# A change to a kernel

A Trainium2 kernel in raw Bass. Each change is traced through the code before it is run; then its result is given, and at the end why.

## The inputs

From the reference program:

~~~python
D_MODEL = 1024
BATCH = 1
SEQ = 2048
DEPTH = 1
DEC_BATCH = 8
DEC_SEQ = 8
PAST_LEN = 4096
PAGE_SIZE = 128
N_MIXERS = 4
W_GRP = D_MODEL // N_MIXERS
D_IN = 9 * W_GRP
LRU_HEADS = 4
LRU_HD = W_GRP // LRU_HEADS
LRU_CONV = 4
LRU_C = 8.0
SCONV_W = 3
S5_CH = 16
S5_GROUPS = W_GRP // S5_CH
S5_STATE = 64
ATT_HEADS = 4
HEAD_DIM = W_GRP // ATT_HEADS
PATTERNS = ((128, 1), (512, 4), (2048, 16))
MAX_WINDOW = 2048
Q_BLK = 128
REL_BUCKETS = 32
REL_MAX_DIST = 2048
N_GROUPS = 4
EXP_PER_GROUP = 8
N_EXPERTS = N_GROUPS * EXP_PER_GROUP
TOP_K = 2
D_EXPERT = 512
MOE_BLK = 128
EPS = 1e-6
NEG = -1e30
kernel_name = 'hybrid_parallel_groups_decode_step'
~~~

The reference program's inputs, by name, type and shape:

~~~text
x_prompt: float32 [1, 2048, 1024]
x_sample: float32 [8, 8, 1024]
c_prompt: float32 [1, 1024]
c_sample: float32 [8, 1024]
state_lru_h: float32 [1, 8, 256]
state_lru_conv: float32 [1, 8, 3, 256]
state_sconv: float32 [1, 8, 2, 256]
state_s5_re: float32 [1, 8, 16, 64]
state_s5_im: float32 [1, 8, 16, 64]
cache_win_k: float32 [1, 8, 2048, 4, 64]
cache_win_v: float32 [1, 8, 2048, 4, 64]
rel_bias: float32 [32, 4]
mod_w: float32 [1, 1024, 6144]
mod_b: float32 [1, 6144]
norm_mix: float32 [1, 1024]
norm_ffn: float32 [1, 1024]
w_in: float32 [1, 1024, 2304]
lru_conv_w: float32 [1, 4, 256]
lru_conv_b: float32 [1, 256]
lru_wa: float32 [1, 4, 64, 64]
lru_ba: float32 [1, 256]
lru_wx: float32 [1, 4, 64, 64]
lru_bx: float32 [1, 256]
lru_lambda: float32 [1, 256]
sconv_w: float32 [1, 3, 256]
s5_log_dt: float32 [1, 16]
s5_a_re: float32 [1, 16, 64]
s5_a_im: float32 [1, 16, 64]
s5_b_re: float32 [1, 16, 64, 16]
s5_b_im: float32 [1, 16, 64, 16]
s5_c_re: float32 [1, 16, 16, 64]
s5_c_im: float32 [1, 16, 16, 64]
s5_d: float32 [1, 256]
s5_glu_w: float32 [1, 256, 512]
s5_glu_b: float32 [1, 512]
q_norm: float32 [1, 64]
k_norm: float32 [1, 64]
out_norm: float32 [1, 1024]
w_out: float32 [1, 1024, 1024]
router_g_w: float32 [1, 1024, 4]
router_g_b: float32 [1, 4]
router_e_w: float32 [1, 1024, 32]
router_e_b: float32 [1, 32]
moe_w_gate: float32 [1, 32, 1024, 512]
moe_w_up: float32 [1, 32, 1024, 512]
moe_w_down: float32 [1, 32, 512, 1024]
~~~

## The kernel

This version passes the check below. Parts that the changes do not touch are left out, as marked.

~~~python
from contextlib import ExitStack
import numpy as np
import concourse.bass as bass
from concourse import mybir
F32 = mybir.dt.float32
I32 = mybir.dt.int32
ALU = mybir.AluOpType
ACT = mybir.ActivationFunctionType
AX = mybir.AxisListType
P = 128
D = 1024
KT = D // P
TP = 2048
NB, NS = 8, 8
T = TP + NB * NS
W = 256
NT = -(-T // P)
# ... lines 18 to 22 left out
NC = NCP + NB
GH = 8
# ... lines 25 to 44 left out
HB = 64
RUNB = T // 128 + 1
NBLK = 32 * RUNB + 1
LOW, HIGH = slice(0, HB), slice(HB, P)
# ... lines 49 to 66 left out
def ring_plan(schedule, tiles):
    base, n = {}, 0
    for step in schedule:
        base[step] = n
        n += tiles.get(step[0], 0)
    return base
def build(nc, A, O):
    with ExitStack() as ctx:
        sems = {}
        def S(name):
            name = AGAIN.get(name, name)
            if name not in sems:
                sems[name] = ctx.enter_context(nc.semaphore(name))
            return sems[name]
        def linker(eng, name):
            count = [0]
            def link(ins):
                count[0] += 1
                ins.then_inc(S(name), 1)
                eng.wait_ge(S(name), count[0])
            return link
        arena = ctx.enter_context(nc.sbuf_tensor("arena", [P, 53200], F32))
        top = [0]
        def take(n, at=None):
            if at is None:
                at = top[0]
                top[0] += n
            assert at + n <= 53200, (at, n)
            return arena[:, at:at + n]
        bank = [ctx.enter_context(nc.psum_tensor(f"bank{i}", [P, 512], F32)) for i in range(8)]
# ... lines 97 to 107 left out
        lg = take(NT * 36).rearrange("p (i n) -> p i n", i=NT)
        zero = lg.rearrange("p i n -> p (i n)")[:, 0:512]
        s5_at = top[0]
# ... lines 111 to 115 left out
        ff_at = top[0]
        ff = take(GH * 9 * 16).rearrange("p (g d c) -> p g d c", g=GH, d=9)
        toep = take(GH * P).rearrange("p (g m) -> p g m", g=GH)
        emat_at = top[0]
        emat = take(GH * P).rearrange("p (g m) -> p g m", g=GH)
        emat2 = take(GH * P).rearrange("p (g m) -> p g m", g=GH)
        hfin_at = top[0]
# ... lines 123 to 125 left out
        h_at = top[0]
        hT = take(KT * T).rearrange("p (k t) -> p k t", k=KT)
        w_at = top[0]
        wz = take(3 * 1024).rearrange("p (n k m) -> p n k m", n=3, k=KT)
        zst = take(2 * T).rearrange("p (n t) -> p n t", n=2)
        m_at = top[0]
        BW = 2144
        buf = [take(BW) for _ in range(9)]
        m_end = top[0]
# ... lines 135 to 137 left out
        v_at = top[0]
# ... lines 139 to 147 left out
        top[0] = s5_at + 3072
        grow = take(3072).rearrange("p (n d) -> p n d", n=3)
        ts = take(2056, s5_at + 3072)
        mw = take(48).rearrange("p (n h) -> p n h", n=12)
# ... lines 152 to 155 left out
        assert top[0] <= h_at
        top[0] = h_at
# ... lines 158 to 160 left out
        kc_at = top[0]
# ... lines 162 to 165 left out
        vc_at = top[0]
        xt = take(2 * 1024).rearrange("p (n d) -> p n d", n=2)
        x1 = take(2 * 1024).rearrange("p (n d) -> p n d", n=2)
        h2 = take(2 * 1024).rearrange("p (n d) -> p n d", n=2)
        h2T = take(2 * 1024).rearrange("p (n k t) -> p n k t", n=2, k=KT)
        vc = take(2 * 2560, vc_at).rearrange("p (n k c) -> p n k c", n=2, k=10)
        vn = take(512, vc_at + 5120).rearrange("p (b c) -> p b c", b=2)
# ... lines 173 to 178 stand in the diff
        nrow = take(1024)
        assert top[0] <= m_at
        top[0] = m_at
# ... lines 182 to 184 left out
        grow_s = take(3072, m_at).rearrange("p (n d) -> p n d", n=3)
# ... lines 186 to 189 left out
        assert top[0] <= 53200
# ... lines 191 to 193 left out
        top[0] = rt_at
        tri = take(P)
        io32 = take(32)
        oh1, oh2, em, tt, R = (take(P).rearrange("p (i e) -> p i e", i=4) for _ in range(5))
# ... lines 198 to 202 left out
        pay = take(NT * 8).bitcast(I32).rearrange("p (i k w) -> p i k w", i=NT, k=2)
        payf = take(NT * 8, top[0] - NT * 8).rearrange("p (i k w) -> p i k w", i=NT, k=2)
        slot = take(24).rearrange("p (n i k) -> p n i k", n=3, k=2)
        rowi = take(NT * 2).bitcast(I32).rearrange("p (i k) -> p i k", k=2)
# ... lines 207 to 210 left out
        assert top[0] <= kc_at
# ... lines 212 to 215 left out
        yb = take(2 * 1024, vc_at + 6144).rearrange("p (s d) -> p s d", s=2)
# ... lines 217 to 219 left out
        top[0] = s5_at
# ... lines 221 to 223 left out
        hh = take(512)
# ... lines 225 to 230 left out
        cur_at = top[0]
# ... lines 232 to 234 left out
        assert top[0] <= h_at
# ... lines 236 to 259 left out
        att_d = dram("att_d", (2, TP, 264))
# ... lines 261 to 266 left out
        def tile(i):
            return ([("qkv", i)] if i < NT else []) + ([("qkn", i - 1)] if 1 <= i <= NT else []) + ([("qkt", i - 2)] if i >= 2 else [])
        SCHEDULE = [("mod",), ("norm1",), *(("z", i, c) for c in range(3) for i in range(2)), ("modp", 0),
# ... lines 270 to 280 left out
        BLOCKS = []
        for c in range(4):
            for n in range(4 * c, 4 * c + 4):
                k0 = max(n - 1, 0)
                BLOCKS.append((0, c, slice(n * QB, (n + 1) * QB), slice(k0 * QB, (n + 1) * QB), range(k0, n + 1)))
            for r in range(4):
                BLOCKS.append((1, c, slice(r + 4 * QB * c, r + 4 * (QB * (c + 1) - 1) + 1, 4),
                               slice(r, r + 4 * (QB * (c + 1) - 1) + 1, 4), range(4 * r, 4 * r + c + 1)))
        NU = 4 * len(BLOCKS)
        def unit(u):
            pair = [("au", u), ("au", u + 1)] if u % 2 == 0 else []
            return [(f, n) for f, n in [("ao", u - 3), *pair, ("at", u - 1), ("ap", u - 2)] if 0 <= n < NU]
        VPART = ((0, 4), (4, 8), (8, 11))
        def sample(u):
            out = []
            if u in (28, 56):
                out.append(("so", u // 28 - 1))
            hf, n = divmod(u, 28)
            if hf < 2:
                for f, first in (("sS", 3), ("sV", 18)):
                    for p in range(2):
                        if 0 <= n - first - 6 * p < 3:
                            out.append((f, 2 * hf + p, n - first - 6 * p))
                if n == 13:
                    out += [("sB", hf), ("sE", hf)]
                if 15 <= n < 18:
                    out.append(("sT", hf, n - 15))
            return out
        def tiles(i, j):
            out = [[("pe", i - 1, 1), ("x", i - 1), ("m1", i + 1)],
# ... lines 311 to 314 left out
                   [("mo", i + 1)],
# ... lines 316 to 326 stand in the diff
                out.append(("pre",))
# ... lines 328 to 335 left out
        ROUTE.setdefault((NT + 1, 2), []).extend([("w1",)] + [(f, 4) for f in RSTEPS] + [("ut",)])
        FIRST_ROW = 48
        for u in range(FIRST_ROW + 8 * (NT + 4)):
            i, j = divmod(u - FIRST_ROW, 8)
            SCHEDULE += unit(u) + sample(u) + (tiles(i - 2, j) if i >= 0 else [])
        B7 = {s: n for n, s in enumerate(s for s in SCHEDULE if s[0] in ("mo", "t", "l", "rk"))}
        SCHEDULE += [("moe",)]
        def batch(b):
            return range(4 * b, min(4 * b + 4, NT))
        ZN = {s[1:]: n for n, s in enumerate(s for s in SCHEDULE if s[0] == "z")}
        TILES = {"A": 10, "s5prep": 4, "s5a": 4, "s5b": 5, "s5c": 8, "outA": 5, "outB": 5, "outC": 5, "glu": 10, "qkt": 1, "tab": 7}
        base = ring_plan(SCHEDULE, TILES)
# ... lines 348 to 367 left out
        def barrier(eng):
# ... lines 369 to 377 left out
                    eng.sem_inc(S("second_part"), 1)
# ... lines 379 to 384 stand in the diff
            for name, before, n in signals:
# ... lines 386 to 402 left out
        def _(sp):
# ... lines 404 to 469 left out
            def qkt(step, i):
                r, t0 = rows(i), i * P
# ... lines 472 to 475 left out
            def bar(step, n):
                if n == 1:
                    for q in range(3):
                        sp.wait_ge(S(f"st_k{q}"), 16 * len(range(q, NT, 3)))
                    sp.wait_ge(S("st_qkT"), 16 * NT)
# ... lines 481 to 505 left out
            def ldq(step, c):
# ... lines 507 to 509 left out
                sp.wait_ge(S("st_qkT"), 16 * min(4 * c + 4, NT))
# ... lines 511 to 517 left out
            def att_out(step, u):
                if u % 4 == 3:
# ... lines 520 to 523 left out
                    sp.dma_start(dst, ost[:, bk % 2]).then_inc(S(f"st_att{bk % 2}"), 16)
            def smp_out(step, hf):
# ... lines 526 to 537 stand in the diff
                    sp.wait_ge(S("st_smp"), 32)
                    for b in range(NB):
# ... lines 540 to 551 stand in the diff
                    sp.wait_ge(S("x1_ready"), i - 1)
                sp.dma_start(xt[0:r, i % 2], A["x"][t0:t0 + r]).then_inc(S(f"ld_xt{i % 2}"), 16)
            def sample_rows(out, c, done):
                rows_of = mod_d[1:9, c * D:(c + 1) * D]
# ... lines 556 to 567 stand in the diff
            def weights_of(e, free):
                s = e % 2
# ... lines 570 to 574 left out
            def pre(step):
                sp.wait_ge(S("att_s"), NU)
                sp.wait_ge(S("att_pv"), NU)
                weights_of(0, None)
            def stored(step):
# ... lines 580 to 584 left out
                sp.wait_ge(S("b7_free"), B7["l", NT - 1] + 1)
                weights_of(1, None)
                sp.dma_start(grow_s[0:64, 0], O["y"][TP:T]).then_inc(S("ld_fin"), 16)
                sample_rows(grow_s[0:64, 1], 5, "ld_fin")
# ... lines 589 to 595 left out
            run({"mod": mod, "modp": modp, "z": z, "wq": wq, "qkv": qkv, "qkt": qkt, "tabl": tabl, "tabs": tab, "ldq": ldq, "bar": bar,
                 "ao": att_out, "so": smp_out, "ma": row_att, "mx": row_in, "xt": row_x, "st": row_out, "grow": grows,
                 "pre": pre, "w1": stored, "moe": moe})
        @block.gpsimd
        def _(pool):
# ... lines 601 to 612 left out
            def load_xa(j):
                xa = ztile(XA, j)
                pool.dma_start(buf[5][:, 3:3 + TP], xa[:, 0:TP]).then_inc(S("ld_lru"), 16)
                pool.dma_start(buf[5][:, 3 + TP:3 + TP + 88].rearrange("p (b s) -> p b s", b=NB)[:, :, 3:11],
                               xa[:, TP:T].rearrange("p (b s) -> p b s", b=NB)).then_inc(S("ld_lru"), 16)
            def load_ga(j):
                pool.dma_start(buf[6][:, 0:T], ztile(GA, j)).then_inc(S("ld_ga"), 16)
            def gluo(step):
                pool.wait_ge(S("mx_full"), base["glu", 1] + 10)
                load_xa(0)
                load_ga(0)
            def conv(step, j):
                rows, st = slice(j * P, j * P + P), stage_a(j)
# ... lines 626 to 630 left out
                pool.dma_start(O["p_lru_conv"][rows], st[:, 9:12]).then_inc(S("st_mix"), 16)
                pool.dma_start(O["s_lru_conv"][rows], st[:, 12:36].rearrange("p (b s) -> p b s", b=NB)).then_inc(S("st_mix"), 16)
# ... lines 633 to 636 left out
            def scan(step, j):
                rows, st = slice(j * P, j * P + P), stage_a(j)
                pool.wait_ge(S("lru_h"), j + 1)
                pool.dma_start(O["p_lru_h"][rows], st[:, 0:1], allow_slow_non_contiguous=True).then_inc(S("st_mix"), 16)
                pool.dma_start(O["s_lru_h"][rows], st[:, 1:9]).then_inc(S("st_mix"), 16)
# ... lines 642 to 645 left out
            def sconv(step, j):
                rows, st = slice(j * P, j * P + P), stage_b(j)
# ... lines 648 to 650 left out
                pool.dma_start(O["p_sconv"][rows], st[:, 0:2]).then_inc(S("st_mix"), 16)
                pool.dma_start(O["s_sconv"][rows], st[:, 2:18].rearrange("p (b s) -> p b s", b=NB)).then_inc(S("st_mix"), 16)
# ... lines 653 to 655 left out
            def outA(step):
                pool.wait_ge(S("mx_full"), base["outA",] + 5)
# ... lines 658 to 674 left out
            def s5_out(step, j):
                pool.wait_ge(S("s5_y"), j + 1)
                pool.wait_ge(S("s5_fin"), j + 1)
                yb = buf[7 + j][:, 0:GH * NC].rearrange("p (g n) -> p g n", g=GH)
                yd = y5_d[j].rearrange("(g c) (s n) -> s c g n", c=SC, s=CL)
                for s in range(CL):
                    pool.dma_start(yd[s], yb[16 * s:16 * s + 16]).then_inc(S("st_y5"), 16)
# ... lines 682 to 701 left out
            def smp(step):
# ... lines 703 to 712 left out
                def values(b):
# ... lines 714 to 716 left out
                    pool.dma_start(vn[0:8, b % 2], O["v"][TP + 8 * b:TP + 8 * b + 8]).then_inc(S(f"ld_vc{b % 2}"), 16)
# ... lines 718 to 722 left out
                pool.dma_start(nrow, A["nffn"].broadcast_to([P, D])).then_inc(S("ld_rows"), 16)
# ... lines 724 to 727 left out
                for q, c in enumerate((2, 4, 3)):
                    pool.dma_start(grow[:, q], mod_d[0:1, c * D:(c + 1) * D].broadcast_to([P, D])).then_inc(S("ld_rows"), 16)
            def rinit(step):
                pool.wait_ge(S("att_pT"), NU)
                pool.wait_ge(S("att_pv"), NU)
                link(pool.memset(dflt, 0))
                link(pool.iota(dflt[:, :, 1], pattern=[[0, NBLK - 1]], base=T, channel_multiplier=1))
# ... lines 735 to 745 stand in the diff
                link(pool.affine_select(out=tri, in_=tri, compare_op=ALU.is_gt, fill=0.0, base=0, pattern=[[1, P]], channel_multiplier=-1))
                pool.sem_inc(S("route_const"), 1)
            def scatter(step, b):
                if b == 0:
                    pool.wait_ge(S("st_dflt"), 32)
# ... lines 751 to 757 stand in the diff
            def moe(step):
# ... lines 759 to 771 left out
                def add(n, s):
# ... lines 773 to 783 left out
                    pool.indirect_dma_start(out=O["y"], out_offset=bass.IndirectOffsetOnAxis(ap=sidx[:, s:s + 1], axis=0),
                                            in_=yb[:, s], in_offset=None, compute_op=ALU.add).then_inc(S("acc"), 16)
# ... lines 786 to 794 left out
                pool.wait_ge(S("st_tok"), 16 * 2 * NT)
# ... lines 796 to 812 left out
                pool.dma_start(grow_s[0:64, 2], O["y"][T + P:T + P + 64]).then_inc(S("ld_sums"), 16)
                pool.wait_ge(S("y_fin"), 1)
                pool.dma_start(O["y"][TP:T], grow_s[0:64, 2]).then_inc(S("st_fin"), 16)
# ... lines 816 to 819 left out
        def _(act):
# ... lines 821 to 825 left out
            def s5par(step):
# ... lines 827 to 831 left out
                link(act.activation(s5p[:, 13], s5p[:, 4], ACT.Exp, scale=float(CL)))
# ... lines 833 to 836 left out
            def norm1(step):
# ... lines 838 to 845 left out
                def rstd(*cs):
                    for c in cs:
                        t0, w = CHUNKS[c]
                        act.wait_ge(S("norm1_mm"), c + 1)
                        link(act.activation(rst1[:, t0:t0 + w], bank[SUMB[c]][:, 0:w], ACT.Ln, bias=eps_c, scale=1.0 / D))
                    t = slice(CHUNKS[cs[0]][0], CHUNKS[cs[-1]][0] + CHUNKS[cs[-1]][1])
                    link(act.activation(rst1[:, t], rst1[:, t], ACT.Exp, scale=-0.5))
                    act.sem_inc(S("norm1_rstd"), len(cs))
                def affine(c):
# ... lines 855 to 857 left out
                    for k in range(AFK):
                        link(act.activation(hT[:, k, t0:t0 + w], hT[:, k, t0:t0 + w], ACT.Identity,
                                            bias=modT[:, k, 0:1], scale=1.0))
# ... lines 861 to 918 left out
            def s5_out(step, j):
                for g in range(GH):
                    n = base[step] + g
# ... lines 922 to 930 left out
            def glu(step, h):
                for m in (2 * h, 2 * h + 1):
                    for c, (t0, w) in enumerate(CHUNKS):
                        n = base[step] + 5 * (m % 2) + c
# ... lines 935 to 945 left out
            def out(step):
                act.wait_ge(S("mixer_done"), done_before(step[0]))
                for c, (t0, w) in enumerate(CHUNKS):
                    n = base[step] + c
                    act.wait_ge(S("mx_full"), n + 1)
                    link(act.activation(buf[2][:, t0:t0 + w], mx(n)[:, 0:w], ACT.Ln, bias=eps_c, scale=1.0 / W))
                    act.sem_inc(S(f"mx_free{n % RB}"), 1)
                link(act.activation(buf[2][:, 0:T], buf[2][:, 0:T], ACT.Exp, scale=-0.5))
                act.sem_inc(S("out_rstd"), 1)
            def qkv(step, i):
                r, t0 = rows(i), i * P
# ... lines 957 to 966 left out
            def qkn(step, i):
                r = rows(i)
# ... lines 969 to 971 left out
            def qkt(step, i):
                r = rows(i)
                n = base[step]
# ... lines 975 to 985 left out
            def tab(step):
                for c in range(7):
                    w = min(512, L1 + L2 + L3 - 512 * c)
                    n = base[step] + c
# ... lines 990 to 999 left out
            def att_turned(step, u):
                if u % 2:
                    w = 128 * len(BLOCKS[u // 4][4])
                    act.wait_ge(S("att_pT"), u + 1)
                    if u >= 4:
                        act.wait_ge(S("att_pv"), u - 3)
# ... lines 1006 to 1011 left out
            def smp_turned(step, hf, q):
# ... lines 1013 to 1015 left out
                if q == 2:
# ... lines 1017 to 1033 stand in the diff
                for k in range(2):
                    link(act.activation(odt[:, i % 2, k, 0:r], bank[7][:, k * P:k * P + r], ACT.Copy, scale=V("out_norm", 6 + k)))
# ... lines 1036 to 1042 stand in the diff
                    act.wait_ge(S("b7_full"), B7["t", i - 2, 1] + 1)
# ... lines 1044 to 1061 stand in the diff
            def gate_exp(step, b):
# ... lines 1063 to 1076 left out
            def moe(step):
# ... lines 1078 to 1081 left out
                def silu(n):
# ... lines 1083 to 1089 left out
                    with act.Else():
                        ready()
                        act.activation(gs[LOW], bank[2][HIGH, :], ACT.Silu).then_inc(S("silu"), 1)
                def out(n, s):
# ... lines 1094 to 1097 left out
                    with act.If(entry(act, two, n) > 0):
                        ready()
                        act.copy(yb[:, s, 512:1024], bank[5][:, :]).then_inc(S("yA"), 1)
                    with act.Else():
                        ready()
                        act.copy(yb[LOW, s, 512:1024], bank[5][HIGH, :]).then_inc(S("yA"), 1)
                def scale(n, s):
# ... lines 1105 to 1107 left out
                    act.activation(fac, g2p, ACT.Identity, bias=curf[:, s, 1:2], scale=curf[:, s, 0:1]).then_inc(S("fac_ready"), 1)
                def body(it):
                    last = isinstance(it, int) and it == LAST
                    for s in range(2):
# ... lines 1112 to 1116 left out
                        scale(n, s)
# ... lines 1118 to 1129 left out
        def _(dve):
            link = linker(dve, "dve_own")
            TT, STT, TS = dve.tensor_tensor, dve.scalar_tensor_tensor, dve.tensor_scalar
            def bc(ap, w):
                return ap.unsqueeze(2).broadcast_to([ap.shape[0], ap.shape[1], w])
            def s5par(step):
# ... lines 1136 to 1142 left out
                def reduce_angle(dst, shift):
                    link(TS(dst, ang, shift, None, ALU.add))
                    link(TS(mag, dst, float(0.5 / np.pi), 12582912.0, ALU.mult, ALU.add))
                    link(TS(mag, mag, 12582912.0, None, ALU.subtract))
                    link(STT(dst, mag, -6.28125, dst, ALU.mult, ALU.add))
                    link(STT(dst, mag, float(-(2 * np.pi - 6.28125)), dst, ALU.mult, ALU.add))
# ... lines 1149 to 1445 left out
            def gluy(step):
                dve.wait_ge(S("ld_glu"), 16 * 5)
                for j in range(2):
                    y, u = buf[j][:, 0:T], buf[2 + j][:, 0:T]
                    link(STT(y, u, V("s5_d", j), y, ALU.mult, ALU.add))
# ... lines 1451 to 1458 left out
            def out(step):
                row = {"outAn": 0, "outBn": 2, "outCn": 4}[step[0]]
                dve.wait_ge(S("out_rstd"), OUTN[step[0][:-1]])
                for j in range(2):
                    o = buf[OUTS[step[0][3]][j]][:, 0:T]
                    link(STT(o, o, V("out_norm", row + j), buf[2][:, 0:T], ALU.mult, ALU.mult))
                dve.sem_inc(S("out_normed"), 1)
                dve.sem_inc(S("mixer_done"), 1)
            def qkv(step, i):
                r = rows(i)
# ... lines 1469 to 1476 left out
            def qkn(step, i):
                r = rows(i)
# ... lines 1479 to 1489 left out
            def att_max(step, u):
# ... lines 1491 to 1495 left out
                if u % 4 == 0 and u >= 8:
                    dve.wait_ge(S(f"st_att{(u // 4) % 2}"), 16 * (u // 8))
                if u >= 4:
                    dve.wait_ge(S("att_pT"), u - 3)
                dve.wait_ge(S("att_s"), u + 1)
                m = ost[:, (u // 4) % 2, u % 4, 64:65]
                link(dve.tensor_tensor_reduce(out=ssb[:, u % 4, 0:w], in0=bank[u % 2][:, 0:w], in1=tab[:, tab.shape[1] - w:],
                                              scale=1.0, scalar=-3e38, op0=ALU.add, op1=ALU.max, accum_out=m))
                link(TS(nmax[:, u % 4:u % 4 + 1], m, -1.0, None, ALU.mult))
                dve.sem_inc(S("att_max"), 1)
            def att_turned(step, u):
                if u % 2 == 0:
                    w = 128 * len(BLOCKS[u // 4][4])
                    dve.wait_ge(S("att_pT"), u + 1)
                    if u >= 4:
                        dve.wait_ge(S("att_pv"), u - 3)
                    link(dve.tensor_copy(pt[:, u % 4, 0:w], bank[2 + u % 2][:, 0:w]))
                    dve.sem_inc(S("att_ptV"), 1)
            def att_out(step, u):
                if u % 4 == 3:
                    bk = u // 4
                    dve.wait_ge(S("att_pv"), u + 1)
                    link(dve.tensor_copy(ost[:, bk % 2, :, 0:64], bank[4][:, 0:256].rearrange("p (h c) -> p h c", h=4)))
                    dve.sem_inc(S("att_o"), 1)
            def smp(step):
                dve.wait_ge(S("ld_q4"), 16)
                link(dve.memset(qb, 0.0))
                for hp in range(2):
                    for hx in range(2):
                        rr = slice(64 * hx, 64 * hx + 64)
                        link(dve.tensor_copy(qb[rr, :, hp, 8 * (2 * hp + hx):8 * (2 * hp + hx) + 8],
                                             qkT[rr, hp, TP:T].rearrange("p (b s) -> p b s", b=NB)))
# ... lines 1528 to 1543 left out
            def smp_out(step, hf):
# ... lines 1545 to 1549 left out
                    dve.wait_ge(S("st_smp"), 16)
                link(dve.tensor_reduce(so, sov.rearrange("p (h c) -> p c h", h=4), AX.X, ALU.add))
# ... lines 1552 to 1564 stand in the diff
                mm_, d1, d2 = (mw[:, n] for n in (1, 2, 3))
                link(TT(mm_, m[:, 0, :, 64], m[:, 1, :, 64], ALU.max))
                link(TT(d1, m[:, 0, :, 64], mm_, ALU.subtract))
# ... lines 1568 to 1578 stand in the diff
                    link(TT(w1, e1, m[:, 0, :, 65], ALU.mult))
                    link(TT(w2, e2, m[:, 1, :, 65], ALU.mult))
                    link(TT(den, w1, w2, ALU.add))
                    link(dve.reciprocal(den, den))
# ... lines 1583 to 1590 left out
                ss = mw[0:r, 9, 0:1]
                link(dve.tensor_tensor_reduce(out=osq[0:r], in0=o, in1=o, scale=1.0, scalar=0.0, op0=ALU.mult, op1=ALU.add, accum_out=ss))
# ... lines 1593 to 1599 stand in the diff
                link(dve.reciprocal(ss, ss))
# ... lines 1601 to 1633 stand in the diff
                link(dve.tensor_reduce(top_[:, 0:n], src, AX.X, ALU.max))
                link(TT(tmp, src, bc(top_[:, 0:n], w), ALU.is_equal))
                link(TT(tmp, tmp, iota, ALU.mult))
                link(dve.tensor_reduce(mn[:, 0:n], tmp, AX.X, ALU.min))
                link(TT(dst, iota, bc(mn[:, 0:n], w), ALU.is_equal))
            def route_group(step, b):
                n, i0 = len(batch(b)), 4 * b
                if b == 0:
                    dve.wait_ge(S("route_const"), 1)
                    link(dve.tensor_copy(io32, io_i[:, 0:32]))
                    link(dve.tensor_copy(nP, io_i[:, 32:33]))
                    link(TS(cbase, io32, 64.0, float(RUNB * P), ALU.add, ALU.mult))
# ... lines 1646 to 1653 stand in the diff
                first_max(o4, g, m1, x4, n, 4)
                link(TT(x4, g, bc(m1[:, 0:n], 4), ALU.subtract))
# ... lines 1656 to 1658 left out
            def route_first(step, b):
                n = len(batch(b))
                first_max(oh1[:, 0:n], em[:, 0:n], m1, tt[:, 0:n], n, 32)
                link(STT(em[:, 0:n], oh1[:, 0:n], -2e30, em[:, 0:n], ALU.mult, ALU.add))
            def route_second(step, b):
# ... lines 1664 to 1672 stand in the diff
                n, i0 = len(batch(b)), 4 * b
                dve.wait_ge(S("rt_e"), b + 1)
                g, p, x = gp[:, 0:n], p1[:, 0:n], dif[:, 0:n]
                link(dve.tensor_reduce(g, gx[:, 0:n], AX.X, ALU.add))
                link(dve.reciprocal(g, g))
# ... lines 1678 to 1686 stand in the diff
                dve.wait_ge(S("rt_mm"), b + 1)
                for i in range(n):
                    link(TT(R[:, i], rk[:, 0, i], cnt, ALU.add))
                    link(TT(cnt, cnt, rk[:, 1, i], ALU.add))
                for k, oh in enumerate((oh1, oh2)):
# ... lines 1692 to 1697 left out
                link(STT(p, c, -float(P), s, ALU.mult, ALU.add))
                link(STT(rowi[:, i0:i0 + n].rearrange("p i k -> p (i k)"), p, float(NBLK), c, ALU.mult, ALU.add))
                dve.sem_inc(S("dest_ready"), 1)
            def units(step):
# ... lines 1702 to 1710 left out
                link(STT(ohu, starts, nP, le, ALU.is_le, ALU.subtract))
# ... lines 1712 to 1716 left out
                link(STT(rem, b, -float(MOEB), cn, ALU.mult, ALU.add))
                link(STT(q8[:, 0:1], ex, float(RUNB), b, ALU.mult, ALU.add))
# ... lines 1719 to 1725 left out
                link(STT(q8[:, 3:4], fl, -2.0, exc, ALU.mult, ALU.add))
# ... lines 1727 to 1731 left out
                link(TS(fl[0:1], fl[0:1], 12582912.0, None, ALU.subtract))
# ... lines 1733 to 1743 stand in the diff
                    dve.tensor_copy(xgT[:, s, 0:4], bank[0][:, :].rearrange("p (k t) -> p k t", k=4)).then_inc(S("xtV"), 1)
                def hidden(n):
# ... lines 1746 to 1750 left out
                    with dve.If(entry(dve, two, n) > 0):
                        ready()
                        TT(hh, gs, bank[3][:, :], ALU.mult).then_inc(S("h_ready2"), 1)
                    with dve.Else():
                        ready()
                        TT(hh[LOW], gs[LOW], bank[3][LOW, :], ALU.mult).then_inc(S("h_ready2"), 1)
# ... lines 1757 to 1760 left out
                def out(n, s):
                    def scaled(rr):
# ... lines 1763 to 1766 left out
                        TT(yb[rr, s, 0:512], bank[4][rr, :], fac[rr, 0:512], ALU.mult).then_inc(S("yH"), 1)
                        dve.wait_ge(S("yA"), n + 1)
                        TT(yb[rr, s, 512:1024], yb[rr, s, 512:1024], fac[rr, 512:1024], ALU.mult).then_inc(S("yV"), 1)
# ... lines 1770 to 1789 left out
                link(TT(grow_s[0:64, 2], grow_s[0:64, 2], grow_s[0:64, 1], ALU.mult))
                link(TT(grow_s[0:64, 2], grow_s[0:64, 2], grow_s[0:64, 0], ALU.add))
                dve.sem_inc(S("y_fin"), 1)
            run({"modp": modp, "s5par": s5par, "norm1": norm1, "Ac": conv, "Ap": lru, "As": scan, "B": sconv, "s5tab": s5tab,
                 "s5prep": s5prep, "s5a": s5_in, "s5b": s5_turn, "gluy": gluy, "gluo": gluo, "outAn": out, "outBn": out, "outCn": out,
                 "qkv": qkv, "qkn": qkn, "bar": barrier(dve),
                 "au": att_max, "at": att_turned, "ao": att_out, "smp": smp, "sB": smp_max, "so": smp_out, "growv": grows,
# ... lines 1797 to 1799 left out
        def _(pe):
# ... lines 1801 to 1938 left out
            def qkv(step, i):
                r, t0 = rows(i), i * P
# ... lines 1941 to 1952 left out
            def qkt(step, i):
                r = rows(i)
                n = base[step]
# ... lines 1956 to 1960 left out
            def tab(step):
                pe.wait_ge(S("ld_tab"), 32)
                for c in range(7):
                    w = min(512, L1 + L2 + L3 - 512 * c)
                    n = base[step] + c
                    mx_take(pe, n)
                    mm(mx(n)[0:4, 0:w], rbx[0:33], tabc[0:33, 512 * c:512 * c + w], start=True, stop=True).then_inc(S("mx_full"), 1)
            def att_scores(step, u):
# ... lines 1969 to 1975 left out
                mm(bank[u % 2][:, 0:128 * len(vt)], qkT[rr, h // 2, q], qkT[rr, 2 + h // 2, k], start=True, stop=True).then_inc(S("att_s"), 1)
# ... lines 1977 to 1984 left out
            def att_pv(step, u):
# ... lines 1986 to 1991 left out
                for c, t in enumerate(vt):
                    ins = mm(bank[4][:, 64 * h:64 * h + 64], pt[:, u % 4, c * P:(c + 1) * P], v[:, t, 64 * h:64 * h + 64],
                             start=(c == 0), stop=(c == len(vt) - 1))
                ins.then_inc(S("att_pv"), 1)
            def smp_scores(step, pair, c):
# ... lines 1997 to 2002 left out
                if hf and p == 0:
                    pe.wait_ge(S("smp_pt"), 3)
                    if c == 2:
                        pe.wait_ge(S("smp_o"), 1)
# ... lines 2007 to 2011 left out
                if c == 2:
                    for hp in range(2):
                        for b, rr in two:
                            ins = mm(bank[7][rr, 256:264], qb[:, b, hp, :], qkT[:, 2 + hp, TP + 8 * b:TP + 8 * b + 8],
# ... lines 2016 to 2025 left out
            def smp_pv(step, pair, part):
# ... lines 2027 to 2032 left out
                for c in range(*VPART[part]):
                    for b, rr in two:
                        if c < 10:
                            mm(bank[7][rr, 0:256], spt[:, c, rr], vc[:, b % 2, c, :], start=(c == 0), stop=False, tile_position=(0, rr.start))
                        else:
# ... lines 2038 to 2044 stand in the diff
                else:
                    pe.wait_ge(S("smp_o"), 2)
                for k in range(2):
# ... lines 2048 to 2054 stand in the diff
                    if i:
                        pe.wait_ge(S("prj_free"), 2 * i - 1 + q)
# ... lines 2057 to 2062 left out
                    ins = mm(bank[5 + q][0:r], l, wo[:, k, 512 * q:512 * q + 512], start=(k == 0), stop=(k == KT - 1))
# ... lines 2064 to 2070 stand in the diff
                    kk = 4 * q + k
# ... lines 2072 to 2078 stand in the diff
                    mm(bank[7][0:r, 0:36], h2T[:, i % 2, k, 0:r], rw[:, k, :], start=(k == 0), stop=False)
# ... lines 2080 to 2088 left out
            def units(step):
                pe.wait_ge(S("ut_ready"), 1)
                pe.wait_ge(S("prj_free"), 2 * NT)
                pe.transpose(bank[6][0:8, 0:P], q8, ident).then_inc(S("ut_mm"), 1)
            def moe(step):
# ... lines 2094 to 2106 left out
                def choose(f, n, s, names):
                    own, t, w = entry(pe, used, n), entry(pe, two, n), entry(pe, par, n)
                    with pe.If(own > 0):
# ... lines 2110 to 2121 left out
                def up(n, s, w, full):
# ... lines 2123 to 2135 left out
                    for k in range(KT):
                        gate = mm(bank[2][HIGH, :], xgT[:, s, k, LOW], wg[w][:, k, :], start=(k == 0), stop=(k == KT - 1), tile_position=(0, HB))
                        rise = mm(bank[3][LOW, :], xgT[:, s, k, LOW], wu[w][:, k, :], start=(k == 0), stop=(k == KT - 1), tile_position=(0, 0))
                    gate.then_inc(S("g_mm"), 1)
                    rise.then_inc(S("u_mm"), 1)
                def hturn(n):
                    hq = hh.rearrange("p (q k) -> p k q", k=4)
# ... lines 2143 to 2148 left out
                def down(n, s, w, full):
# ... lines 2150 to 2159 left out
                    else:
                        for k in range(4):
                            mm(bank[4][LOW, :], hhT[:, k, LOW], wd[w][:, k, 0:512], start=(k == 0), stop=(k == 3), tile_position=(0, 0))
                            ins = mm(bank[5][HIGH, :], hhT[:, k, LOW], wd[w][:, k, 512:1024], start=(k == 0), stop=(k == 3), tile_position=(0, HB))
# ... lines 2164 to 2198 left out
        add = np.where(n > 0, np.log(np.maximum(n, 1)), NEG)
        out.append(np.concatenate([oh, add[None]], axis=0))
# ... lines 2201 to 2286 left out
~~~

## The check

Each version is built for the chip and then run in the instruction-level simulator with its race detector on. The run must end, and the outputs must be finite and agree with the reference within bounds. A version can fail by a data race, a semaphore race, a deadlock, NaN or inf, wrong values, a read of memory that it has not written, or a refusal by the build. The simulator fills memory that was never written with NaN and refuses most reads of bytes that still belong to an earlier tile.

## Change 1, to the kernel above

~~~diff
--- before.py
+++ after.py
@@ -173,6 +173,7 @@
         spp = take(1288, vc_at + 5632)
         sov = take(256, vc_at + 6920)
         spt = take(11 * P).rearrange("p (n m) -> p n m", n=11)
+        shift_s = take(1024, top[0] - 11 * P)
         rw = take(288).rearrange("p (k n) -> p k n", k=KT)
         rb = take(36)
         osq = take(256)
@@ -316,11 +317,13 @@
                    [("t", i - 1, 0)],
                    [("t", i - 1, 1)]][j]
             out = [("p", i, j // 4, j % 4)] + out
-            if (i, j) in ((-1, 4), (9, 0)):
-                out.append(("grow", int(i > 0)))
-            out = [s for s in out if s[0] == "grow" or 0 <= s[1] < NT]
-            if (i, j) in ((-1, 4), (10, 2)):
-                out.append(("growv", int(i > 0)))
+            out = [s for s in out if 0 <= s[1] < NT]
+            if (i, j) == (-1, 4):
+                out.append(("growv", 0))
+            if (i, j) == (-1, 5):
+                out.append(("grow", 1))
+            if (i, j) == (0, 0):
+                out.append(("growv", 1))
             if (i, j) == (7, 0):
                 out.append(("rinit",))
             if (i, j) == (9, 5):
@@ -379,6 +382,11 @@
             return f
         def rows(i):
             return min(P, T - i * P)
+        OWN = 1
+        def row_at(i):
+            return TP if i == OWN else P * (i - (i > OWN))
+        def row_count(i):
+            return T - TP if i == OWN else P
         def entry(eng, row, n, lo=0, hi=1):
             return eng.value_load(row[0:1, bass.ds(n, 1)], min_val=lo, max_val=hi)
         def skipped(eng, signals):
@@ -526,12 +534,12 @@
                 sp.wait_ge(S("smp_o"), hf + 1)
                 sp.dma_start(smp_d[4 * hf:4 * hf + 4].rearrange("b h s c -> (b h s) c"), so).then_inc(S("st_smp"), 16)
             def row_att(step, i):
-                t0 = i * P
+                t0 = row_at(i)
                 if i >= 2:
                     sp.wait_ge(S("mrg_o"), i - 1)
-                if i < NT - 1:
+                if i != OWN:
                     for q in range(2):
-                        sp.wait_ge(S(f"st_att{q}"), 64 * (i // 4 + 1))
+                        sp.wait_ge(S(f"st_att{q}"), 64 * (t0 // 512 + 1))
                     sp.dma_start(ma[:, i % 2].rearrange("p q h c -> p q (h c)"),
                                  att_d[:, t0:t0 + P].rearrange("q t c -> t q c")).then_inc(S(f"ld_ma{i % 2}"), 16)
                 else:
@@ -540,12 +548,12 @@
                         sp.dma_start(od[8 * b:8 * b + 8, i % 2].rearrange("p (h c) -> p h c", h=4),
                                      smp_d[b].rearrange("h s c -> s h c")).then_inc(S("ld_od"), 16)
             def row_in(step, i):
-                r, t0 = rows(i), i * P
+                r, t0 = row_count(i), row_at(i)
                 if i >= 2:
                     sp.wait_ge(S("prj_mm"), 2 * (i - 1))
                 sp.dma_start(mixl[:, i % 2, :, 0:r], mix_d[:, :, t0:t0 + r].rearrange("k p t -> p k t")).then_inc(S(f"ld_mix{i % 2}"), 16)
             def row_x(step, i):
-                r, t0 = rows(i), i * P
+                r, t0 = row_count(i), row_at(i)
                 if i < 2:
                     sp.wait_ge(S("smp_o"), 2)
                 else:
@@ -556,12 +564,11 @@
                 sp.dma_start(out, rows_of.unsqueeze(1).broadcast_to([NB, NS, D])).then_inc(S(done), 16)
             def grows(step, own):
                 if own:
-                    sp.wait_ge(S("att_s"), NU)
-                    sp.wait_ge(S("att_pv"), NU)
-                    for q, c in enumerate((2, 4, 3)):
-                        sample_rows(grow_s[0:64, q], c, "ld_rows_s")
+                    sp.wait_ge(S("smp_o"), 2)
+                    for rows_to, c in ((x1[0:64, OWN], 2), (h2[0:64, OWN], 4), (shift_s[0:64], 3)):
+                        sample_rows(rows_to, c, "ld_rows_s")
             def row_out(step, i):
-                r, t0 = rows(i), i * P
+                r, t0 = row_count(i), row_at(i)
                 sp.wait_ge(S("h2_ready"), i + 1)
                 sp.dma_start(O["y"][t0:t0 + r], x1[0:r, i % 2]).then_inc(S(f"st_x1{i % 2}"), 16)
                 sp.dma_start(h2_d[t0:t0 + r], h2[0:r, i % 2]).then_inc(S(f"st_h2{i % 2}"), 16)
@@ -735,11 +742,12 @@
                 pool.dma_start(tok_v[:, 0:NBLK - 1, :], dflt).then_inc(S("st_dflt"), 16)
                 pool.dma_start(tok_v[:, NBLK - 1:NBLK, :], dflt[:, 0:1, :]).then_inc(S("st_dflt"), 16)
                 link(pool.memset(pay, 0))
-                for w in range(2):
-                    for k in range(2):
-                        link(pool.iota(pay[:, :, k, w], pattern=[[P, NT]], base=0, channel_multiplier=1))
                 for k in range(2):
-                    link(pool.iota(pay[:, NT - 1:NT, k, 1], pattern=[[0, 1]], base=T + P, channel_multiplier=1))
+                    for w in range(2):
+                        link(pool.iota(pay[:, 0:1, k, w], pattern=[[0, 1]], base=0, channel_multiplier=1))
+                        link(pool.iota(pay[:, 2:NT, k, w], pattern=[[P, NT - 2]], base=P, channel_multiplier=1))
+                    link(pool.iota(pay[:, OWN:OWN + 1, k, 0], pattern=[[0, 1]], base=TP, channel_multiplier=1))
+                    link(pool.iota(pay[:, OWN:OWN + 1, k, 1], pattern=[[0, 1]], base=T + P, channel_multiplier=1))
                 link(pool.iota(io_i[:, 0:32], pattern=[[1, 32]], base=-64, channel_multiplier=0))
                 link(pool.iota(io_i[:, 32:33], pattern=[[0, 1]], base=0, channel_multiplier=1))
                 link(pool.memset(tri, 1.0))
@@ -751,7 +759,7 @@
                 pool.wait_ge(S("pay_ready"), b + 1)
                 pool.wait_ge(S("dest_ready"), b + 1)
                 for i in batch(b):
-                    r = rows(i)
+                    r = row_count(i)
                     for k in range(2):
                         pool.indirect_dma_start(out=tok_d, out_offset=bass.IndirectOffsetOnAxis(ap=rowi[0:r, i, k:k + 1], axis=0),
                                                 in_=pay[0:r, i, k], in_offset=None).then_inc(S("st_tok"), 16)
@@ -1017,17 +1025,17 @@
                     link(act.copy(spt[0:8, 10], bank[7][0:8, 2 * P:3 * P]))
                 act.sem_inc(S("smp_pt"), 1)
             def mrg_exp(step, i):
-                if i < NT - 1:
+                if i != OWN:
                     act.wait_ge(S("mrg_d"), i + 1)
                     link(act.activation(mw[:, 4:6], mw[:, 2:4], ACT.Exp))
                     act.sem_inc(S("mrg_e"), 1)
             def mrg_sqrt(step, i):
-                r = rows(i)
+                r = row_count(i)
                 act.wait_ge(S("mrg_ss"), i + 1)
                 link(act.activation(mw[0:r, 9, 0:1], mw[0:r, 9, 0:1], ACT.Sqrt))
                 act.sem_inc(S("mrg_sqrt"), 1)
             def mrg_turned(step, i):
-                r = rows(i)
+                r = row_count(i)
                 act.wait_ge(S("b7_full"), B7[step] + 1)
                 if i >= 2:
                     act.wait_ge(S("prj_mm"), 2 * (i - 1))
@@ -1036,7 +1044,7 @@
                 act.sem_inc(S("b7_free"), 1)
                 act.sem_inc(S("odT_ready"), 1)
             def x1_squares(step, i):
-                r = rows(i)
+                r = row_count(i)
                 act.wait_ge(S("x1_ready"), i + 1)
                 if i >= 2:
                     act.wait_ge(S(f"st_h2{i % 2}"), 16 * (i // 2))
@@ -1044,18 +1052,18 @@
                 link(act.activation(h2[0:r, i % 2], x1[0:r, i % 2], ACT.Square, accum_out=mw[0:r, 10, 0:1]))
                 act.sem_inc(S("x1_ss"), 1)
             def x1_sqrt(step, i):
-                r = rows(i)
+                r = row_count(i)
                 act.wait_ge(S("x1_var"), i + 1)
                 link(act.activation(mw[0:r, 10, 0:1], mw[0:r, 10, 0:1], ACT.Sqrt))
                 act.sem_inc(S("x1_sqrt"), 1)
             def h2_turned(step, i, q):
-                r = rows(i)
+                r = row_count(i)
                 act.wait_ge(S("b7_full"), B7[step] + 1)
                 link(act.copy(h2T[:, i % 2, 4 * q:4 * q + 4, 0:r], bank[7][:, :].rearrange("p (k t) -> p k t", k=4)[:, :, 0:r]))
                 act.sem_inc(S("b7_free"), 1)
                 act.sem_inc(S("h2T_ready"), 1)
             def logits(step, i):
-                r = rows(i)
+                r = row_count(i)
                 act.wait_ge(S("b7_full"), B7[step] + 1)
                 link(act.copy(lg[0:r, i], bank[7][0:r, 0:36]))
                 act.sem_inc(S("b7_free"), 1)
@@ -1552,13 +1560,14 @@
                 link(TS(so, so, sst[:, 3:4], None, ALU.mult))
                 dve.sem_inc(S("smp_o"), 1)
             def grows(step, own):
-                g, r = (grow_s, 64) if own else (grow, P)
-                dve.wait_ge(S("ld_rows"), 16 * 4)
                 if own:
                     dve.wait_ge(S("ld_rows_s"), 16 * 3)
-                link(STT(g[0:r, 1], g[0:r, 1], 1.0, nrow[0:r], ALU.add, ALU.mult))
+                    link(STT(nrow[0:64], h2[0:64, OWN], 1.0, nrow[0:64], ALU.add, ALU.mult))
+                else:
+                    dve.wait_ge(S("ld_rows"), 16 * 4)
+                    link(STT(grow[:, 1], grow[:, 1], 1.0, nrow, ALU.add, ALU.mult))
             def mrg_max(step, i):
-                if i == NT - 1:
+                if i == OWN:
                     return
                 dve.wait_ge(S(f"ld_ma{i % 2}"), 16 * (i // 2 + 1))
                 m = ma[:, i % 2]
@@ -1568,11 +1577,11 @@
                 link(TT(d2, m[:, 1, :, 64], mm_, ALU.subtract))
                 dve.sem_inc(S("mrg_d"), 1)
             def mrg_sum(step, i):
-                r = rows(i)
+                r = row_count(i)
                 o = od[0:r, i % 2]
                 if i >= 2:
                     dve.wait_ge(S("b7_full"), B7["mo", i - 2] + 1)
-                if i < NT - 1:
+                if i != OWN:
                     m = ma[:, i % 2]
                     e1, e2, den, w1, w2 = (mw[:, n] for n in (4, 5, 6, 7, 8))
                     dve.wait_ge(S("mrg_e"), i + 1)
@@ -1593,7 +1602,7 @@
                 link(TS(ss, ss, 1.0 / W, EPS, ALU.mult, ALU.add))
                 dve.sem_inc(S("mrg_ss"), 1)
             def mrg_norm(step, i):
-                r = rows(i)
+                r = row_count(i)
                 o = od[0:r, i % 2]
                 ss = mw[0:r, 9, 0:1]
                 dve.wait_ge(S("mrg_sqrt"), i + 1)
@@ -1601,33 +1610,33 @@
                 link(TS(o, o, ss, None, ALU.mult))
                 dve.sem_inc(S("mrg_o"), 1)
             def prj_gate(step, i, q):
-                r = rows(i)
-                g = grow_s if i == NT - 1 else grow
+                r = row_count(i)
                 if q == 0 and i >= 2:
                     dve.wait_ge(S(f"st_x1{i % 2}"), 16 * (i // 2))
                 c = slice(512 * q, 512 * q + 512)
                 dve.wait_ge(S("prj_mm"), 2 * i + q + 1)
-                link(TT(x1[0:r, i % 2, c], bank[5 + q][0:r], g[0:r, 0, c], ALU.mult))
+                gate = x1[0:r, i % 2, c] if i == OWN else grow[:, 0, c]
+                link(TT(x1[0:r, i % 2, c], bank[5 + q][0:r], gate, ALU.mult))
                 dve.sem_inc(S("prj_free"), 1)
             def x1_sum(step, i):
-                r = rows(i)
+                r = row_count(i)
                 dve.wait_ge(S(f"ld_xt{i % 2}"), 16 * (i // 2 + 1))
                 link(TT(x1[0:r, i % 2], x1[0:r, i % 2], xt[0:r, i % 2], ALU.add))
                 dve.sem_inc(S("x1_ready"), 1)
             def x1_var(step, i):
-                ss = mw[0:rows(i), 10, 0:1]
+                ss = mw[0:row_count(i), 10, 0:1]
                 dve.wait_ge(S("x1_ss"), i + 1)
                 link(TS(ss, ss, 1.0 / D, EPS, ALU.mult, ALU.add))
                 dve.sem_inc(S("x1_var"), 1)
             def x1_norm(step, i):
-                r = rows(i)
-                g = grow_s if i == NT - 1 else grow
+                r = row_count(i)
+                scale, shift = (nrow[0:r], shift_s[0:r]) if i == OWN else (grow[:, 1], grow[:, 2])
                 ss = mw[0:r, 10, 0:1]
                 dve.wait_ge(S("x1_sqrt"), i + 1)
                 link(dve.reciprocal(ss, ss))
                 h = h2[0:r, i % 2]
-                link(STT(h, x1[0:r, i % 2], ss, g[0:r, 1], ALU.mult, ALU.mult))
-                link(TT(h, h, g[0:r, 2], ALU.add))
+                link(STT(h, x1[0:r, i % 2], ss, scale, ALU.mult, ALU.mult))
+                link(TT(h, h, shift, ALU.add))
                 dve.sem_inc(S("h2_ready"), 1)
             def first_max(dst, src, top_, tmp, n, w):
                 iota = io32[:, 0:w].unsqueeze(1).broadcast_to([P, n, w])
@@ -1646,8 +1655,8 @@
                     link(dve.tensor_copy(cnt, cbase))
                     link(dve.memset(q8, 0.0))
                     link(dve.memset(ones32, 1.0))
-                if b == 4:
-                    link(dve.memset(lg[64:128, NT - 1], 0.0))
+                if b == 0:
+                    link(dve.memset(lg[64:128, OWN], 0.0))
                 dve.wait_ge(S("b7_free"), B7["l", batch(b)[-1]] + 1)
                 g, e = lg[:, i0:i0 + n, 0:4], lg[:, i0:i0 + n, 4:36]
                 o4, x4, p4, E = one4[:, 0:n], gx[:, 0:n], pen[:, 0:n], em[:, 0:n]
@@ -1664,9 +1673,9 @@
                 n = len(batch(b))
                 first_max(oh2[:, 0:n], em[:, 0:n], m2, tt[:, 0:n], n, 32)
                 link(TT(dif[:, 0:n], m2[:, 0:n], m1[:, 0:n], ALU.subtract))
-                if b == 4:
-                    link(dve.memset(oh1[64:128, 0:1], 0.0))
-                    link(dve.memset(oh2[64:128, 0:1], 0.0))
+                if b == 0:
+                    link(dve.memset(oh1[64:128, OWN:OWN + 1], 0.0))
+                    link(dve.memset(oh2[64:128, OWN:OWN + 1], 0.0))
                 link(TT(em[:, 0:n], oh1[:, 0:n], oh2[:, 0:n], ALU.add))
                 dve.sem_inc(S("rt_oh"), 1)
             def route_gates(step, b):
@@ -1678,9 +1687,9 @@
                 link(TS(p, x, 1.0, None, ALU.add))
                 link(dve.reciprocal(p, p))
                 link(TT(p, p, g, ALU.mult))
-                w = 3 if b == 4 else 2
-                link(dve.tensor_copy(payf[:, i0:i0 + n, 0, w], p))
-                link(TT(payf[:, i0:i0 + n, 1, w], p, x, ALU.mult))
+                for a, z, w in ((0, 1, 2), (1, 2, 3), (2, 4, 2)) if b == 0 else ((0, n, 2),):
+                    link(dve.tensor_copy(payf[:, i0 + a:i0 + z, 0, w], p[:, a:z]))
+                    link(TT(payf[:, i0 + a:i0 + z, 1, w], p[:, a:z], x[:, a:z], ALU.mult))
                 dve.sem_inc(S("pay_ready"), 1)
             def route_slots(step, b):
                 n, i0 = len(batch(b)), 4 * b
@@ -1733,11 +1742,11 @@
                 link(TS(nadd, fl[0:1], 32.0, None, ALU.mult))
                 link(TS(fl[0:1], fl[0:1], float(LAST), None, ALU.min))
                 link(TS(ngat, fl[0:1], 16.0, 32.0, ALU.mult, ALU.add))
-                link(dve.memset(hh[HIGH], 0.0))
-                link(dve.memset(yb[HIGH], 0.0))
                 dve.wait_ge(S("ut_mm"), 1)
                 link(dve.tensor_copy(tabi[0:8], bank[6][0:8, 0:P]))
                 dve.sem_inc(S("route_done"), 1)
+                link(dve.memset(hh[HIGH], 0.0))
+                link(dve.memset(yb[HIGH], 0.0))
             def moe(step):
                 def xt_half(n, s):
                     dve.wait_ge(S("xT_mm"), n * 2 + 1)
@@ -2038,7 +2047,7 @@
                             mm(bank[7][rr, 0:256], spt[0:8, 10, rr], vn[0:8, b % 2], start=False, stop=True,
                                tile_position=(0, rr.start)).then_inc(S("smp_pv"), 1)
             def mrg_turn(step, i):
-                r = rows(i)
+                r = row_count(i)
                 pe.wait_ge(S("mrg_o"), i + 1)
                 if B7[step]:
                     pe.wait_ge(S("b7_free"), B7[step])
@@ -2048,7 +2057,7 @@
                     ins = pe.transpose(bank[7][:, k * P:k * P + r], od[0:r, i % 2, k * P:(k + 1) * P], ident[0:r, 0:r])
                 ins.then_inc(S("b7_full"), 1)
             def prj(step, i, q, part):
-                r = rows(i)
+                r = row_count(i)
                 if part == 0:
                     if q == 0:
                         pe.wait_ge(S(f"ld_mix{i % 2}"), 16 * (i // 2 + 1))
@@ -2064,7 +2073,7 @@
                 if part == 3:
                     ins.then_inc(S("prj_mm"), 1)
             def h2_turn(step, i, q):
-                r = rows(i)
+                r = row_count(i)
                 pe.wait_ge(S("h2_ready"), i + 1)
                 pe.wait_ge(S("b7_free"), B7[step])
                 for k in range(4):
@@ -2072,7 +2081,7 @@
                     ins = pe.transpose(bank[7][:, k * P:k * P + r], h2[0:r, i % 2, kk * P:(kk + 1) * P], ident[0:r, 0:r])
                 ins.then_inc(S("b7_full"), 1)
             def logits(step, i):
-                r = rows(i)
+                r = row_count(i)
                 pe.wait_ge(S("b7_free"), B7[step])
                 pe.wait_ge(S("h2T_ready"), 2 * i + 2)
                 for k in range(KT):
~~~

### Trace

1. The hunks, in the diff's order.
 - Allocation: `shift_s`, 1024 words, laid over the start of `spt`.
 - `tiles`: step `("grow", 0)` goes; `growv 0` at (-1, 4), `grow 1` at (-1, 5), `growv 1` at (0, 0).
 - `OWN = 1`, `row_at`, `row_count`.
 - SP `row_att`, `row_in`, `row_x`, `row_out`: new row positions; `st_att*`, `ld_od`.
 - SP `grows`: loads into `x1[0:64, 1]`, `h2[0:64, 1]`, `shift_s`; now waits for `smp_o`.
 - Pool: `pay` iotas, and `scatter` row counts.
 - ACT: `mrg_exp` condition; row counts elsewhere (`mrg_d`, `mrg_e`).
 - DVE: `grows`, `mrg_max`, `mrg_sum`, `prj_gate`, `x1_norm`, routing memsets, payload columns, later memsets of `hh` and `yb`; row counts elsewhere.
 - PE: row counts.

2. Row map. NT is ceil(2112 / 128) = 17. `row_at(0)` = 0, `row_at(1)` = 2048, `row_at(2)` = 128, `row_at(16)` = 1920. Counts are 128, 64, 128, ..., 128. Together they cover rows 0 to 2111 once each, so all slices stay in bounds.

3. `shift_s`. `take(1024, top[0] - 11 * P)` puts it on the first 1024 of `spt`'s 1408 words and does not move `top`, so no space is added. Does a live `spt` get overwritten? SP first runs `sp.wait_ge(S("smp_o"), 2)`. DVE makes that second increment at the end of the second half's `smp_out`, the end of the sample chain that consumes `spt` through `smp_pv`. Printed lines put the overwrite at the end of that chain.

4. `x1` and `h2` slot 1. With offsets from `vc_at`, `x1` slot 1 is words 3072 to 4095 (inside `vc`), and `h2` slot 1 is 5120 to 6143 (`vn`, and part of `spp`). The same `smp_o` wait precedes the loads. DVE's `growv 1` waits `ld_rows_s` at 48 before reading `h2`, and multiplies into `nrow[0:64]`. `growv 0` stands at u = 60 and `growv 1` at u = 64, so the full `nrow` is used for `grow[:, 1]` first, on the same engine with `link` waits. The gate in `x1[0:64, 1]` is read by `prj_gate` in place, element for element, after that `ld_rows_s` wait. This holds.

5. Removed `("grow", 0)`. SP's `grows` has all its body under `if own:`, so for SP that step did nothing. Pool issues the `ld_rows` loads, in `smp`; no verdict is rested on them.

6. SP order for the sample tile. Does SP reach `ma 1`, which waits `st_smp` at 32, before it has issued `("so", 1)`? `so 1` is placed at u = 56, ahead of `tiles` in the same u. Tiles start at `tiles(-2, ...)`, u = 48, and `ma 0` has to be emitted there or later, so a uniform offset puts `ma 1` at `tiles(-1, ...)` or later, u ≥ 56. No self-block arises there.

7. `st_att` thresholds. `64 * (t0 // 512 + 1)`: tile 2 has t0 = 128 and needs 64; tile 5 has t0 = 512 and needs 128; tile 16 has t0 = 1920 and needs 256. Each chunk has 8 blocks, 4 per parity, 16 each, hence 64 per chunk and parity. The totals agree.

8. The merge handshake. DVE `mrg_max` has `if i == OWN: return` ahead of `dve.sem_inc(S("mrg_d"), 1)`. ACT `mrg_exp` has `if i != OWN:` around `act.wait_ge(S("mrg_d"), i + 1)` and `act.sem_inc(S("mrg_e"), 1)`. DVE `mrg_sum` has `if i != OWN:` around `dve.wait_ge(S("mrg_e"), i + 1)`. Thresholds still count tiles by i, while increments now skip tile 1. Can tile 2 proceed?
 - Tile 0: `mrg_d` goes to 1; ACT waits 1, passes; `mrg_e` goes to 1; DVE waits 1, passes.
 - Tile 1: `mrg_max` returns, `mrg_exp` does nothing, `mrg_sum` takes the `od` branch. Both semaphores stay at 1.
 - Tile 2: `mrg_max` raises `mrg_d` to 2. ACT waits for 3. `mrg_e` stays at 1, and DVE's `mrg_sum` waits for 3.

9. Could a later increment release it? `mrg_max` for tile 3 is `("m1", i + 1)` at `tiles(2, 0)`. It stands on DVE's queue behind tile 2's `mrg_sum`: `mw[:, 2:4]` holds one tile's differences at a time, and PE's tile-2 transpose (`mo`, at `i + 1`) needs tile 2 merged in `tiles(1, ...)`. Even with the order set aside, the sums cannot work: there are 16 increments of each semaphore over the kernel (tiles 0 and 2 to 16), and tile 16 waits for 17. In the earlier code the skipped tile was 16, the last, so tile 15's wait for 16 matched. The body of `mrg_exp` is printed whole and has no `else` increment; `mrg_max`'s early return is printed too.

10. Consequence. The Trainium skill's architecture page says each engine has its own instruction stream and synchronises through semaphores. ACT stops at its wait, DVE stops at `mrg_e`, and `mrg_o` never reaches 3, so neither PE's `mrg_turn` for tile 2 nor SP's `row_att` for tile 4, which waits `mrg_o` at 3, can pass.

11. Remaining places, briefly. `pay`: word 0 of tile 1 is TP + p and word 1 is T + P + p; tiles 2 to 16 start at base 128 with step 128, matching `row_at`. Gates go to column 2 for tiles 0, 2, 3 and column 3 for tile 1; the last batch has n = 1 and uses `(0, n, 2)`. The `lg[64:128, OWN]` memset sits before batch 0 reads it, on the upper partitions, while ACT writes only 0 to 63. The `st_x11` wait in `prj_gate` for tile 3 orders the sample rows' store before the later reload of `O["y"][TP:T]`. The late `hh` and `yb` memsets remain on DVE ahead of its `moe`.

12. Weighing. Steps 3 to 7 and 11 show no certain fault. Step 8 shows a wait that no schedule can satisfy, met at the third row tile, before any routing or expert work. The forecast is a hang on the merge semaphores.

Verdict before the run: it deadlocks (chance of passing: 3 in 100).

### Result

The version deadlocked.

~~~text
DeadlockException: Deadlock detected!
simulate(): machine quiescent with 34 timeline(s) still parked — deadlock:
  core 0 I-12913: parked on SemWait { wait: SyncWait { sync_type: semaphore, id: 154, ant_name: Some("glu_gelu"), wait_mode: sem_ge_imm, wait_value: Some(18), wait_reg: None }, receive_overhead_ns: 29 }
  core 0 I-1367: parked on SemWait { wait: SyncWait { sync_type: semaphore, id: 155, ant_name: Some("glu_y"), wait_mode: sem_ge_imm, wait_value: Some(128), wait_reg: None }, receive_overhead_ns: 8 }
  core 0 I-3782: parked on SemWait { wait: SyncWait { sync_type: semaphore, id: 107, ant_name: Some("ld_x1"), wait_mode: sem_ge_imm, wait_value: Some(3), wait_reg: None }, receive_overhead_ns: 8 }
  core 0 I-391: parked on SemWait { wait: SyncWait { sync_type: semaphore, id: 154, ant_name: Some("glu_gelu"), wait_mode: sem_ge_imm, wait_value: Some(18), wait_reg: None }, receive_overhead_ns: 0 }
  core 0 I-7976: parked on SemWait { wait: SyncWait { sync_type: semaphore, id: 109, ant_name: Some("ld_x2"), wait_mode: sem_ge_imm, wait_value: Some(3), wait_reg: None }, receive_overhead_ns: 7 }
[cut]
~~~

## Trying a fix

Step 8: the cut message's `ld_x1` and `ld_x2` waits for 3 are likely aliased `mrg_d` and `mrg_e` at tile 2. Count merged tiles only. The same slip sits in `ld_ma1`: tile 1 loads no `ma`, so tile 3 gets 16 yet waits for 32.

~~~diff
--- before.py
+++ after.py
@@ -1027,5 +1027,5 @@
             def mrg_exp(step, i):
                 if i != OWN:
-                    act.wait_ge(S("mrg_d"), i + 1)
+                    act.wait_ge(S("mrg_d"), i + (i < OWN))
                     link(act.activation(mw[:, 4:6], mw[:, 2:4], ACT.Exp))
                     act.sem_inc(S("mrg_e"), 1)
@@ -1570,5 +1570,5 @@
                 if i == OWN:
                     return
-                dve.wait_ge(S(f"ld_ma{i % 2}"), 16 * (i // 2 + 1))
+                dve.wait_ge(S(f"ld_ma{i % 2}"), 16 * (i // 2 + (i % 2 != OWN)))
                 m = ma[:, i % 2]
                 mm_, d1, d2 = (mw[:, n] for n in (1, 2, 3))
@@ -1585,5 +1585,5 @@
                     m = ma[:, i % 2]
                     e1, e2, den, w1, w2 = (mw[:, n] for n in (4, 5, 6, 7, 8))
-                    dve.wait_ge(S("mrg_e"), i + 1)
+                    dve.wait_ge(S("mrg_e"), i + (i < OWN))
                     link(TT(w1, e1, m[:, 0, :, 65], ALU.mult))
                     link(TT(w2, e2, m[:, 1, :, 65], ALU.mult))
~~~

`mrg_d` and `mrg_e` now wait for 1 at tile 0 and for 2 to 16 at tiles 2 to 16, matching 16 increments each. `ld_ma0` keeps its thresholds; `ld_ma1` waits for 16 at tile 3 and 112 at tile 15, matching seven loads. No space or instruction is added. The main risk is a race or a wrong value later in the reordered row and routing work, which the hang hid. Chance of passing: 80 in 100.

The patched version passed the check.

The run confirms that the kernel now ends within the check's bounds, though it was not run on a chip. The patch cures the fault: the thresholds count what is really signalled, and each wait still asks for its own tile's signal, so no order or overlap is lost. The `ld_ma1` hunk was not tested alone. That `ld_x1` and `ld_x2` stand for the merge semaphores rests on a left-out table, as the try says.

## Why change 1 failed

The rule, from the code: a wait must not exceed the increments that can precede it. The kernel before the change skipped the last tile, so no later count was short. The hang page of the Trainium skill lists unsatisfiable semaphore waits as a cause of hangs, so a chip would be expected to hang too.

The trace in hindsight. The forecast was right, and step 8 decided it; step 9's total of 16 increments against 17 recounts correctly.

The trace did miss the `ld_ma1` count: step 8 did not compare `16 * (i // 2 + 1)` with loads that skip tile 1. Tile 5's load, which would supply the missing 16, waits for `mrg_o` at 4, which tile 3 must give, so this alone would have stopped tile 3. No run showed that hang, since the patched version mends both counts at once.

Step 6 assumed that `ma` is emitted at a uniform offset, and step 9 where tile 2's `mrg_sum` stands; those lines are left out.

To carry over. When the exceptional tile of a loop moves from last to an earlier position, recount every semaphore that the exceptional tile does not increment, DMA load counters per slot included, at the first later tile that waits for it: here tile 2 for `mrg_d` and `mrg_e`, and tile 3 for `ld_ma1`.
